# A change to a kernel

A Trainium2 kernel in raw Bass. Each change is traced through the code before it is run; then its result is given, and at the end why.

## The inputs

From the reference program:

~~~python
D_MODEL = 2048
BATCH = 1
SEQ = 256
DEPTH = 1
CHUNK = 64
Q_BLOCK = 128
FOX_HEADS = 8
FOX_HEAD_DIM = 128
DIFF_HEADS = 8
DIFF_QK_DIM = 64
DIFF_HEAD_DIM = 2 * DIFF_QK_DIM
ROPE_DIM = DIFF_QK_DIM // 4
ROPE_THETA = 500000.0
D_FF = 5504
CONV_WIDTH = 3
EPS = 1e-6
NEG_INF = -1e30
FOX_W = FOX_HEADS * FOX_HEAD_DIM
DIFF_W = DIFF_HEADS * DIFF_HEAD_DIM
MIX_W = FOX_W + DIFF_W
IN_COLS = 3 * FOX_W + FOX_HEADS + 3 * DIFF_W
kernel_name = "hybrid_fox_diffattn_convffn"
_drawn_inputs = setup_inputs
def setup_inputs(seed: int = 0) -> dict:
    key = jax.random.key(seed)
    ks = jax.random.split(key, 20)
    f32 = jnp.float32
    nrm = lambda k, shape, s: jax.random.normal(k, shape, f32) * s
    gain = lambda k, shape: 1.0 + 0.02 * jax.random.normal(k, shape, f32)
    return {
        "x": jax.random.normal(ks[0], (BATCH, SEQ, D_MODEL), f32),
        "norm1_g": gain(ks[1], (DEPTH, D_MODEL)),
        "w_in": nrm(ks[2], (DEPTH, D_MODEL, IN_COLS), D_MODEL ** -0.5),
        "b_forget": 3.0 + 0.5 * jax.random.normal(ks[3], (DEPTH, FOX_HEADS), f32),
        "fox_q_g": gain(ks[4], (DEPTH, FOX_HEAD_DIM)),
        "fox_k_g": gain(ks[5], (DEPTH, FOX_HEAD_DIM)),
        "diff_q_g": gain(ks[6], (DEPTH, DIFF_QK_DIM)),
        "diff_k_g": gain(ks[7], (DEPTH, DIFF_QK_DIM)),
        "lam_q1": nrm(ks[8], (DEPTH, DIFF_QK_DIM), 0.1),
        "lam_k1": nrm(ks[9], (DEPTH, DIFF_QK_DIM), 0.1),
        "lam_q2": nrm(ks[10], (DEPTH, DIFF_QK_DIM), 0.1),
        "lam_k2": nrm(ks[11], (DEPTH, DIFF_QK_DIM), 0.1),
        "diff_subln_g": gain(ks[12], (DEPTH, DIFF_HEAD_DIM)),
        "w_out": nrm(ks[13], (DEPTH, MIX_W, D_MODEL), MIX_W ** -0.5),
        "norm2_g": gain(ks[14], (DEPTH, D_MODEL)),
        "w_up": nrm(ks[15], (DEPTH, D_MODEL, 2 * D_FF), D_MODEL ** -0.5),
        "conv_w": nrm(ks[16], (DEPTH, CONV_WIDTH, 2 * D_FF), CONV_WIDTH ** -0.5),
        "conv_b": nrm(ks[17], (DEPTH, 2 * D_FF), 0.02),
        "w_down": nrm(ks[18], (DEPTH, D_FF, D_MODEL), D_FF ** -0.5),
    }
def setup_inputs(seed=0):
    import zlib
    import numpy as np
    out = dict(_drawn_inputs(seed))
    spreads = {}
    factors = {'norm1_g': 2.754,
     'fox_q_g': 8.0,
     'fox_k_g': 8.0,
     'diff_q_g': 4.749,
     'diff_k_g': 5.14,
     'lam_k1': 8.0,
     'lam_q2': 8.0,
     'diff_subln_g': 5.8,
     'norm2_g': 4.179,
     'conv_b': 4.385}
    for name, (base, spread) in spreads.items():
        noise = np.random.default_rng([zlib.crc32(name.encode()), seed]).standard_normal(out[name].shape)
        drawn = base * np.exp(spread * noise) if base else spread * noise
        out[name] = __import__('jax').numpy.asarray(drawn.astype(out[name].dtype))
    for name, factor in factors.items():
        out[name] = (out[name] * factor).astype(out[name].dtype)
    return out
~~~

## The kernel

This version passes the check below. Parts that the changes do not touch are left out, as marked.

~~~python
from contextlib import ExitStack
import numpy as np
import concourse.bass as bass
from concourse import mybir
F32 = mybir.dt.float32
F32R = mybir.dt.float32r
ALU = mybir.AluOpType
ACT = mybir.ActivationFunctionType
AX_X = mybir.AxisListType.X
P = 128
S, D, F = 256, 2048, 5504
H = 8
HD = 128
HEADS = 2 * H
M = S // P
KT = D // P
FT = F // P
QKV = 3 * HD
CHUNK, ROPE_HALF, DQK = 64, 8, 64
EPS = 1e-6
NEG = -1e30
LAMBDA_INIT = 0.2
RING = 4
# ... lines 24 to 30 stand in the diff
FULL = FT // BATCH
LAST = FT - FULL * BATCH
# ... lines 33 to 40 left out
BLOCK = 512
HALF = BLOCK // 2
OUT_BLOCKS = D // BLOCK
TILES = BLOCK // P
BLOCKS = [(m, blk) for blk in range(2) for m in range(M)]
SROW = P + S
TW = 8 * 4 * ROPE_HALF
C_TRIG, C_ID, C_DM, C_FM, C_END = np.cumsum([0, 8 * ROPE_HALF, P, SROW, SROW]).tolist()
# ... lines 49 to 52 left out
B_T, B_S, B_O = 4, 5, 7
UP_BANKS = [[0, 1, 2, 3], [4, 5, 6, 7]]
PAIR = [(h, b) for b in range(3) for h in (0, 1)] + [(0, 3)] + [(h, c - h) for c in range(4, 8) for h in (0, 1)] + [(1, 7)]
# ... lines 56 to 72 stand in the diff
        def sem(name):
            return ctx.enter_context(nc.semaphore(name))
        ps = ctx.enter_context(nc.psum_tensor("ps", [P, 8 * 512], F32))
        raw = sb("raw", RING * PW)
        w_hi = sb("w_hi", RING * PW, F32R)
        w_lo = sb("w_lo", RING * PW, F32R)
# ... lines 79 to 88 left out
        xs = sb("xs", KT * 2 * S, F32R, stack=up_in)
        with ExitStack() as att:
            def sa(name, cols, dt=F32, parts=P):
                return sb(name, cols, dt, parts, att)
            with ExitStack() as early:
                raw_ahead = sb("raw_ahead", AHEAD * W0, stack=early)
            mixed = sa("mixed", KT * 2 * S, F32R)
# ... lines 96 to 117 left out
            r1 = sa("r1", M)
# ... lines 119 to 123 left out
            sg = sa("sg", 1)
            with ExitStack() as early:
                xtok = sb("xtok", M * D, stack=early)
            cbc = sa("cbc", H * S)
            s_sb = sa("s_sb", 2 * SROW)
# ... lines 129 to 135 stand in the diff
        a_s = sb("a_s", RING * 2 * S, F32R, stack=hidden)
        ut, utT = [sb(n, M * 2 * UW, stack=hidden) for n in ("ut", "utT")]
# ... lines 138 to 148 left out
        w_first, hi_first, lo_first = sem("w_first"), sem("hi_first"), sem("lo_first")
        chunk_ready, fox_landed, fox_ready = sem("chunk_ready"), sem("fox_landed"), sem("fox_ready")
        r1_in, r1_ln, r1_guess, r1_sq, r1_half = [sem("r1_" + n) for n in ("in", "ln", "guess", "sq", "half")]
        rstd_in, rstd_ln, rstd_guess, rstd_sq = [sem("rstd_" + n) for n in ("in", "ln", "guess", "sq")]
        ors_in, ors_ln, ors_guess, ors_sq, ors_half = [sem("ors_" + n) for n in ("in", "ln", "guess", "sq", "half")]
        r2_in, r2_ln, r2_guess, r2_sq, r2_half = [sem("r2_" + n) for n in ("in", "ln", "guess", "sq", "half")]
        xhi_ready, xs_ready = sem("xhi_ready"), sem("xs_ready")
        xsum_done, xsum_added = sem("xsum_done"), sem("xsum_added")
        r1_ready, eps_ready = sem("r1_ready"), sem("eps_ready")
        hi_ready, split_done, piece_used = sem("hi_ready"), sem("split_done"), sem("piece_used")
# ... lines 159 to 163 left out
        p_turned, p_stored, p_landed, p_copied = sem("p_turned"), sem("p_stored"), sem("p_landed"), sem("p_copied")
        tp_done, qkT_ready, s_done = sem("tp_done"), sem("qkT_ready"), sem("s_done")
# ... lines 166 to 172 stand in the diff
        z_abs, z_ln = sem("z_abs"), sem("z_ln")
        head_bias, z_raw = sem("head_bias"), sem("z_raw")
# ... lines 175 to 182 left out
        def bank(b, lo=0, n=512):
            return ps[:, b * 512 + lo:b * 512 + lo + n]
        def f32(ap):
            return ap.bitcast(F32)
        def slot(t, s, n=PW, at=0):
            return t[:, s * PW + at:s * PW + at + n]
# ... lines 189 to 198 left out
        def tile(t, i, n=S, width=S, at=0):
            return t[:, bass.ds(i * width + at, n)]
        def weave(ap):
# ... lines 202 to 207 stand in the diff
            return ap.rearrange("p (j k) -> p k j", k=2)
        def down_bank(o, m, blk):
# ... lines 210 to 216 left out
        def x1_block(o, m, blk, at=0, n=BLOCK):
# ... lines 218 to 220 left out
        ident = const[:, C_ID:C_ID + P]
        block = ctx.enter_context(nc.Block())
        @block.sync
        def _(sp):
# ... lines 225 to 244 left out
            def in_pieces(i):
                for b in range(RING):
                    sp.wait_ge(split_done, i * RING + (b - RING + 1))
                    sp.dma_start(slot(raw, b, W1), win_d[bass.ds(i * (RING * P) + (b - 8) * P, P), :]
                                 ).then_inc(raw_landed[b], 16)
            def load_piece(g):
                sp.wait_ge(split_done, g - RING + 1)
                if g < IN_PIECES:
                    sp.dma_start(slot(raw, g % RING, W1), win_d[(g - 8) * P:(g - 7) * P, :]).then_inc(raw_landed[g % RING], 16)
# ... lines 254 to 256 left out
            def store_p(f):
                sp.wait_ge(p_turned, bounced(f))
                if f > P0:
                    sp.wait_ge(p_landed, 64 * bounced(f - 1))
                sp.dma_start(p_d, pdT[:]).then_inc(p_stored, 16)
            def read_p(f):
                sp.wait_ge(p_stored, 16 * bounced(f))
                if P0 < f <= H + 1:
                    sp.wait_ge(p_copied, bounced(f - 1))
                if f > H + 1:
                    sp.wait_ge(pv_done, f - 1)
# ... lines 268 to 273 stand in the diff
                    sp.wait_ge(xs_ready, KT)
                sp.dma_start(xT[:, c * PW:(c + 1) * PW], xtok_d[m][:, k * PW:(k + 1) * PW]).then_inc(x_again, 16)
            sp.dma_start(const[:, 0:C_EARLY], const_d[:, 0:C_EARLY]).then_inc(const_landed, 16)
            with sp.Fori(4, 2 * P0 + 2) as i:
                in_pieces(i)
            for f in range(P0, HEADS):
                for b in range(8):
# ... lines 281 to 289 stand in the diff
                        read_p(f)
# ... lines 291 to 301 left out
            def rest_pieces(first, stop, w):
                with sp.Fori(first // RING, stop // RING) as i:
                    for b in range(RING):
                        sp.wait_ge(split_done, i * RING + (b - RING + 1))
# ... lines 306 to 310 left out
            for g in range(ALL_PIECES // RING * RING, ALL_PIECES):
                sp.wait_ge(split_done, g - RING + 1)
# ... lines 313 to 326 left out
        def _(pe):
            def mm3_tokens(p, W, kt, s, k2):
                wh, wl = weave(slot(w_hi, s, W, k2 * W)), weave(slot(w_lo, s, W, k2 * W))
                for m in range(M):
                    o = bank(2 * p + m, 0, W)
                    xh = xs[:, kt * 2 * S + m * P:kt * 2 * S + (m + 1) * P]
                    xl = xs[:, kt * 2 * S + S + m * P:kt * 2 * S + S + (m + 1) * P]
# ... lines 334 to 346 left out
            def scores(f, kind):
                pe.wait_ge(qkT_ready, f)
                rows = [slice(0, P)] if kind == "fox" else [slice(c * DQK, (c + 1) * DQK) for c in range(2)]
                for qb in range(M):
                    for c, r in enumerate(rows):
                        w = (qb + 1) * P
                        last = pe.matmul(bank(B_S + c, qb * P, w), qkT[r, qb * P:(qb + 1) * P], qkT[r, S:S + w], start=True,
                                         stop=True, skip_group_check=True)
                last.then_inc(s_done, 1)
            def prob_transposes(f, kind):
                pe.wait_ge(p_ready, f)
                src = s_sb if kind == "fox" else pd
# ... lines 359 to 375 stand in the diff
                pe.matmul(bank(B_O, P, P), pT[:, P:S], v[0], start=False, stop=False, skip_group_check=True)
                pe.matmul(bank(B_O, P, P), pT[:, S:SROW], v[1], start=False, stop=True,
# ... lines 378 to 394 stand in the diff
                    last = pe.transpose(ps[0:H, B_T * 512 + m * P:B_T * 512 + (m + 1) * P],
                                        z[:, 5 * M * H + m * H:5 * M * H + (m + 1) * H], ident)
                last.then_inc(c_turned, 1)
            def attention_steps(f, p, kind, b, at):
                if b == at.get("turn"):
                    transposes(f, p, kind)
                if b == at["scores"]:
                    scores(f, kind)
# ... lines 403 to 409 stand in the diff
                    pe.wait_ge(evac_done, f * 4 - 4)
                for k2 in range(2):
                    last = mm3_tokens(par, QKV, 2 * b + k2, b % RING, k2)
                last.then_inc(piece_used, 1)
            def frame(f, par, kind, at=None, trail=False, forget=False, spill=False):
                for b in range(8):
                    projection(f, par, b)
                    if trail and b == TRAIL_AT["values"]:
# ... lines 418 to 425 stand in the diff
            pe.wait_ge(ones_set, 1)
# ... lines 427 to 438 stand in the diff
                last.then_inc(piece_used, 1)
            for b in range(8):
# ... lines 441 to 448 left out
                if b == 6:
                    pe.wait_ge(rowmax_done, 1)
                    scores(2, "diff")
                    prob_transposes(1, "diff")
                if b == 7:
# ... lines 454 to 472 stand in the diff
            frame(H + 2, 0, "fox", BLOCK_AT, spill=True)
            with pe.Fori(H // 2 + 1, H - 1) as i:
                frame(i * 2 + 1, 1, "fox", BLOCK_AT, spill=True)
                frame(i * 2 + 2, 0, "fox", BLOCK_AT, spill=True)
            frame(HEADS - 1, 1, "fox", BLOCK_AT, spill=True)
            def out_piece(blk, b):
                g = 8 * blk + b
                pe.wait_ge(split_done, OUT0 + g + 1)
                if b == 0 and blk < 2:
                    pe.wait_ge(evac_done, 4 * (HEADS - 1 + blk))
                for k2 in range(2):
                    kt = 2 * b + k2
                    if blk == 0 and kt >= KT - 2:
                        pe.wait_ge(mixlo_done, kt + 1)
                    wh, wl = [weave(slot(w, g % RING, BLOCK, k2 * BLOCK)) for w in (w_hi, w_lo)]
                    for m in range(M):
                        xh, xl = [tile(mixed, kt, P, 2 * S, m * S + h * P) for h in range(2)]
                        o = bank(2 * blk + m)
                        pe.matmul(o, xh, wh, start=(kt == 0), stop=False, skip_group_check=True)
                        pe.matmul(o, xh, wl, start=False, stop=False, skip_group_check=True)
                        last = pe.matmul(o, xl, wh, start=False, stop=(kt == KT - 1), skip_group_check=True)
# ... lines 494 to 504 stand in the diff
            def up_piece(nb, k, banks, w):
                pe.wait_ge(split_done, nb * KT + (UP0 + k + 1))
                for m in range(M):
                    xh, xl = [xs[:, k * 2 * S + m * S + h * P:k * 2 * S + m * S + (h + 1) * P] for h in range(2)]
                    for gv in range(2):
                        o = bank(banks[2 * m + gv], 0, w)
                        wh, wl = [weave(slot(t, k % RING, w, gv * w)) for t in (w_hi, w_lo)]
# ... lines 512 to 570 left out
        def _(act):
# ... lines 572 to 606 left out
            def move_qk(f, c):
# ... lines 608 to 610 left out
                src = qnT[32 * i:32 * (i + 1), :].rearrange("p (m n j t) -> p m n j t", m=M, n=2, j=4)[:, :, :, jj]
# ... lines 612 to 615 left out
            def exps(f, kind):
                act.wait_ge(negmax_done, f)
                for c in range(1 if kind == "fox" else 2):
                    for qb in range(2):
                        lo, n = c * SROW + qb * P, P * (1 + qb)
# ... lines 621 to 624 left out
            def copy_pT(f, unscaled=False):
                act.wait_ge(pt_done, pe_turned(f))
                if unscaled:
                    act.wait_ge(r1_ready, 1)
                    act.activation(pT[:, 0:S], bank(B_T, 0, S), ACT.Copy, scale=r1[:, 0:1])
# ... lines 630 to 647 stand in the diff
                    last = act.activation(osq[:, m * P:(m + 1) * P], bank(B_O, m * P, P), ACT.Square,
                                          accum_out=oss[:, m:m + 1])
                last.then_inc(osq_done, 1)
            def out_guess(f):
                guess_rsqrt(org[:], oms[:], ors_in, ors_ln, ors_guess, f)
            def attention_steps(f, kind, b, at):
                if b == at.get("turn"):
                    copy_qkT(f, kind)
                if b == at["scores"]:
                    exps(f, kind)
# ... lines 658 to 671 stand in the diff
                        act.activation(z[:, m * H:(m + 1) * H], z[:, m * H:(m + 1) * H], ACT.Copy,
                                       scale=r1[:, m:m + 1]).then_inc(z_evac, 1)
# ... lines 674 to 684 left out
            def frame(f, par, kind, next_kind, at=None, trail=False, last=False, forget=False, blocks=False, spill=False):
                for b in range(8):
                    if b == 7:
                        evacuate(f * 8 + 8, par, par)
                        if next_kind == "diff" or blocks:
                            head_norm(f + 1, next_kind)
# ... lines 691 to 696 stand in the diff
                        for c in range(*MOVES.get(b, (0, 0))):
                            move_qk(f, c)
                        if b == at["scores"]:
# ... lines 700 to 707 stand in the diff
                        forget_steps(b)
            def first_pair(g):
                h, b = PAIR[g]
                if g < HALVED:
                    half = (W1 if h else W0) // 2
                    for k in range(2):
# ... lines 714 to 719 left out
                        act.activation(slot(w_hi, g, half, k * half), slot(raw, g, half, k * half),
                                       ACT.Copy).then_inc(hi_ready if k else hi_first, 1)
# ... lines 722 to 728 left out
                act.activation(slot(w_hi, g % RING, w), first_raw(g, w), ACT.Copy).then_inc(hi_ready, 1)
# ... lines 730 to 747 left out
            for b in range(8):
                if b == 7:
                    exps(2, "diff")
# ... lines 751 to 761 left out
                    exps(1, "diff")
                    copy_qkT(2, "diff")
                if b == 6:
                    copy_pT(1, unscaled=True)
                if b == 7:
                    head_norm(3, "diff")
            for b in range(8):
# ... lines 769 to 790 stand in the diff
            frame(H + 1, 1, "fox", "fox", DIFF_AT, trail=True)
            frame(H + 2, 0, "fox", "fox", BLOCK_AT, blocks=True, spill=True)
            with act.Fori(H // 2 + 1, H - 1) as i:
                frame(i * 2 + 1, 1, "fox", "fox", BLOCK_AT, blocks=True, spill=True)
# ... lines 795 to 801 left out
            def move_x1(blk, c):
# ... lines 803 to 807 left out
                src = turned_block(blk)[32 * i:32 * (i + 1), :]
                src = src.rearrange("p (m n j t) -> p m n j t", m=M, n=TILES, j=4)[:, :, :, jj]
                dst = x1f[32 * jj:32 * (jj + 1), :].rearrange("p (n m t) -> p m n t", n=TILES, m=M)[:, :, :, 32 * i:32 * (i + 1)]
                act.activation(dst, src, ACT.Copy).then_inc(x1_moved, 1)
            def x1_hi(n):
                act.wait_ge(x1_moved, (n // TILES + 1) * 16)
                act.activation(part(tile(xs, n, 2 * S, 2 * S), 0), by_half(tile(x1f, n % TILES)), ACT.Copy,
                               scale=tile(vec, n, 1, 1, V_G2)).then_inc(x1hi_done, 1)
# ... lines 816 to 824 left out
            def out_split(g):
# ... lines 826 to 836 stand in the diff
                    x1_steps(blk - 1, b)
            def evacuate_up(pb, m, par, w):
                act.wait_ge(piece_used, pb * KT + (UP0 + KT))
                if not (isinstance(pb, int) and pb == 0):
                    act.wait_ge(u_turned, pb * 2)
                for gv in range(2):
                    at = (2 * m + gv) * w
                    act.activation(ut[:, at:at + w], bank(UP_BANKS[par][2 * m + gv], 0, w), ACT.Copy,
                                   scale=r2[:, m:m + 1]).then_inc(u_evac, 1)
            def move_up(pb, c, par, w):
# ... lines 847 to 853 left out
                src = utT[32 * i:32 * (i + 1), 0:2 * n * P].rearrange("p (m n j t) -> p m n j t", m=M, n=n, j=4)[:, :, :, jj]
                dst = uT[32 * jj:32 * (jj + 1), par * 2 * BATCH * UB:(par * 2 * BATCH + n) * UB].rearrange("p (n q) -> p n q", q=UB)
                dst = dst[:, :, 2:UB].rearrange("p n (m t) -> p m n t", m=M)[:, :, :, 32 * i:32 * (i + 1)]
                act.activation(dst, src, ACT.Copy).then_inc(u_moved, 1)
            def conv_tap2(pb, t, gate, par, tiles):
# ... lines 859 to 862 left out
                act.activation(conv_half(y2_t, t % 2, gate), pre_conv(par, t if gate else tiles + t, 2), ACT.Identity,
                               scale=tile(conv, i, 1, 8, off + 2), bias=tile(conv, i, 1, 8, off + 3)
# ... lines 865 to 946 left out
        def _(dve):
# ... lines 948 to 1027 left out
            def normalise(f, kind, first=False):
# ... lines 1029 to 1043 left out
                dve.scalar_tensor_tensor(out=rll[:], in0=lsum[:, 0:2], scalar=lams[:, 1:2], in1=rl[:, 2:4], op0=ALU.mult,
                                         op1=ALU.mult).then_inc(lrecip_done, 1)
                dve.wait_ge(lrecip_done, f)
                for qb in range(2):
                    lo, w = qb * P, P * (1 + qb)
# ... lines 1049 to 1052 left out
            def turn_p(f, kind):
                src = s_sb[:, 0:SROW] if kind == "fox" else pd[:]
                dve.wait_ge(p_ready, f)
                if not (isinstance(f, int) and f == P0):
                    dve.wait_ge(p_stored, f * 16 - 16 * P0)
                dve.transpose(pdT[:].rearrange("p (j s t) -> p j s t", j=4, s=3),
                              src.rearrange("p (s j t) -> p j s t", j=4, s=3)).then_inc(p_turned, 1)
            def out_stats(f):
                dve.wait_ge(osq_done, f)
                dve.scalar_tensor_tensor(out=oms[:], in0=oss[:], scalar=1.0 / HD, in1=tile(le, f % 2, M, M), op0=ALU.mult,
                                         op1=ALU.add).then_inc(ors_in, 1)
            def norm_o(f):
                newton(ors[:], oms[:], org[:], onm[:], ors_guess, f, ors_sq, ors_half, ors_done)
                dve.wait_ge(ors_done, f)
# ... lines 1067 to 1081 stand in the diff
                    dve.wait_ge(cbc_landed, 16)
                    dve.wait_ge(cq_landed, 16)
                for qb in range(2):
                    lo, w = qb * P, P * (1 + qb)
# ... lines 1086 to 1089 left out
                last.then_inc(head_bias, H + 1 if first else 1)
            def z_part(i):
                return z[:, i * M * H:(i + 1) * M * H]
            def before_split(f, kind, b, at, trail=False, p_blocks=False):
                if b == at["scores"]:
                    row_maxima(f, kind)
                if b == at["scores"] + 1:
# ... lines 1097 to 1113 stand in the diff
                                  None, ALU.mult)
                dve.scalar_tensor_tensor(out=qsc[:], in0=vec[:, V_DQ:V_DQ + 1], scalar=float(DQK) ** 0.5,
                                         in1=vec[:, V_DK:V_DK + 1], op0=ALU.mult, op1=ALU.mult).then_inc(gains_ready, 1)
                dve.tensor_scalar(sg[:], vec[:, V_SG:V_SG + 1], 1.0 - LAMBDA_INIT, None, ALU.mult)
# ... lines 1118 to 1122 left out
            def mean_square_x():
# ... lines 1124 to 1126 left out
                dve.tensor_scalar(rms_in[:], rms_in[:], 1.0 / D, EPS, ALU.mult, ALU.add).then_inc(r1_in, 1)
                dve.wait_ge(r1_in, 1)
                dve.tensor_scalar(eps_q[:], rms_in[:], DQK * EPS, None, ALU.mult).then_inc(eps_ready, 1)
            def rms_x():
                newton(r1[:], rms_in[:], r1g[:], nt1[:], r1_guess, 1, r1_sq, r1_half, r1_ready)
            def lam():
                dve.wait_ge(lam_exp, 1)
                dve.tensor_tensor(lams[:, 0:1], lams[:, 3:4], lams[:, 2:3], ALU.subtract).then_inc(par_step, 1)
# ... lines 1135 to 1144 left out
            def forget_log():
                dve.wait_ge(z_ln, 1)
                dve.tensor_tensor(z_part(5), z_part(4), z_part(0), ALU.subtract).then_inc(nlf_ready, 1)
# ... lines 1148 to 1158 left out
            def frame(f, p, kind, next_kind, at=None, trail=False, last=False, forget=False, turn=False, spill=False,
                      p_blocks=True):
                for b in range(8):
                    before_split(f, kind, b, at, trail, p_blocks)
                    if b == 7:
                        norm_stats(f + 1, next_kind)
                        if p_blocks and at is BLOCK_AT:
                            turn_p(f, kind)
                        norm_apply(f + 1, 1 - p, next_kind)
                    if forget and b == FORGET_AT["log"]:
                        forget_log()
# ... lines 1170 to 1175 stand in the diff
                    if forget:
                        forget_steps(b)
            def first_pair(g):
# ... lines 1179 to 1181 left out
                if g < HALVED:
                    half = (W1 if h else W0) // 2
                    for k in range(2):
                        if h == 0:
                            x_lo(2 * b + k)
                        dve.wait_ge(hi_ready if k else hi_first, g + 1)
                        dve.tensor_tensor(slot(w_lo, g, half, k * half), slot(raw, g, half, k * half),
                                          f32(slot(w_hi, g, half, k * half)),
                                          ALU.subtract).then_inc(split_done if k else lo_first, 1)
# ... lines 1191 to 1195 left out
                dve.wait_ge(hi_ready, g + 1)
                dve.tensor_tensor(slot(w_lo, g % RING, w), first_raw(g, w), f32(slot(w_hi, g % RING, w)),
                                  ALU.subtract).then_inc(split_done, 1)
# ... lines 1199 to 1214 left out
            for b in range(8):
                if b == 3:
                    row_maxima(1, "diff")
                if b == 5:
                    normalise(1, "diff", first=True)
                if b == 6:
                    dve.wait_ge(p_ready, 1)
                    row_maxima(2, "diff")
# ... lines 1223 to 1228 stand in the diff
                    norm_apply(2, 1, "diff")
                if b == 2:
                    lam()
                if b == 7:
# ... lines 1233 to 1247 stand in the diff
                if b == 0:
# ... lines 1249 to 1257 stand in the diff
            frame(H + 2, 1, "fox", "fox", BLOCK_AT, turn=True, spill=True)
# ... lines 1259 to 1265 stand in the diff
                    dve.wait_ge(x_again, 64)
                for m in range(M):
                    x1 = x1_block(0, m, blk)
                    dve.tensor_tensor(x1, bank(2 * blk + m), x1, ALU.add).then_inc(x1_done, 1)
# ... lines 1270 to 1275 left out
            def x1_lo(n):
                dve.wait_ge(x1hi_done, n + 1)
                xst = tile(xs, n, 2 * S, 2 * S)
                dve.scalar_tensor_tensor(out=part(xst, 1), in0=by_half(tile(x1f, n % TILES)), scalar=tile(vec, n, 1, 1, V_G2),
                                         in1=part(f32(xst), 0), op0=ALU.mult,
                                         op1=ALU.subtract).then_inc(h2_ready, 1)
# ... lines 1282 to 1287 left out
            def out_split(g):
                split_lo(OUT0 + g, g % RING)
# ... lines 1290 to 1296 stand in the diff
                for b in range(8):
# ... lines 1298 to 1307 left out
            def conv_taps(pb, t, gate, par, tiles):
# ... lines 1309 to 1311 left out
                dve.scalar_tensor_tensor(out=y1, in0=pre_conv(par, n, 1), scalar=tile(conv, i, 1, 8, c + 1),
                                         in1=y1, op0=ALU.mult, op1=ALU.add).then_inc(g_y1 if gate else v_y1, 1)
# ... lines 1314 to 1316 left out
                dve.scalar_tensor_tensor(out=y, in0=pre_conv(par, n, 0), scalar=tile(conv, i, 1, 8, c),
                                         in1=y1, op0=ALU.mult, op1=ALU.add).then_inc(g_y if gate else v_y, 1)
# ... lines 1319 to 1481 left out
    turn = 2 * ROPE_HALF
# ... lines 1483 to 1492 left out
    return dict(xT=f(xT), xtok=f(np.asarray(x)[0].reshape(M, P, D)), w0=f(head(0)), win=f(win), wrest=f(np.concatenate([wo, up, down])), const=f(const),
                row=f(row), vec=f(cw))
# ... lines 1495 to 1504 left out
~~~

## The check

Each version is built for the chip and then run in the instruction-level simulator with its race detector on. The run must end, and the outputs must be finite and agree with the reference within bounds. A version can fail by a data race, a semaphore race, a deadlock, NaN or inf, wrong values, a read of memory that it has not written, or a refusal by the build. The simulator fills memory that was never written with NaN and refuses most reads of bytes that still belong to an earlier tile. The race detector takes semaphore waits and drains, with what follows from them, as order. Queue order serves between TensorE's matmuls and transposes, except in the row-tile case below; on another engine it does not order a compute instruction's write after an earlier compute instruction's read, whatever the distance. It also counts as data races, when nothing orders them, two engines on one PSUM bank and 32-partition quadrant, reads included; two matmuls from different row tiles of one tiling mode into one bank and quadrant; and two Pool instructions in which different Q7 cores both read or both write the same 16 partitions, the cores being counted from each operand's start partition. A wait on an engine's compute instruction covers its earlier compute instructions. Most reads of SBUF or PSUM bytes last written under another tensor's name are refused, padding included.

## Change 1, to the kernel above

~~~diff
--- before.py
+++ after.py
@@ -24,7 +24,7 @@
 PW = 1024
 W0 = 2 * (QKV + H)
 W1 = 2 * QKV
-WARM_UP = 11
+WARM_UP = 7
 XW = 2 * S
 IN_PIECES = 8 * HEADS
 BATCH = 4
@@ -56,17 +56,19 @@
 X_BEFORE = (2, 4, 6, 7, 9, 11, 13)
 HALVED, AHEAD = 4, 8
 PAIR_END0 = PAIR.index((0, 7)) + 1
-P0, P_STOP = 4, HEADS - 1
+P0, P_STOP = 2, HEADS
 BLOCK_AT = dict(scores=5)
 MOVES = {1: (0, 5), 2: (5, 16)}
 DIFF_AT = dict(turn=2, scores=3)
-TRAIL_AT = dict(values=2, sums=2, norm=2, turn=4, hi=5, lo=6)
+TRAIL_AT = dict(copy=1, values=4, sums=4, stats=5, guess=6, norm=6, mix=5)
 CONV_TAIL = {11 + 3 * t: (FULL - 1, t, BATCH) for t in range(BATCH)} | {28 + 3 * t: (FULL, t, LAST) for t in range(LAST)}
 FORGET_AT = dict(scale=0, logits=0, exp=1, log=2, turn=3)
 OUT_AT = dict(turn=1, scores=2, probs=4, values=5)
+LAST_BLOCK_VALUES = 4
 def hybrid_layer_kernel(nc, xT_d, xtok_d, w0_d, win_d, wrest_d, const_d, row_d, vec_d, out_d):
     c_d = nc.dram_tensor("c_scratch", (H, S), F32, kind="Internal").ap()
     p_d = nc.dram_tensor("p_scratch", (P, SROW), F32, kind="Internal").ap()
+    o_d = nc.dram_tensor("o_scratch", (P, S), F32, kind="Internal").ap()
     with ExitStack() as ctx:
         def sb(name, cols, dt=F32, parts=P, stack=ctx):
             return stack.enter_context(nc.sbuf_tensor(name, [parts, cols], dt))
@@ -129,7 +131,7 @@
             pd, pdT, p_read = [sa(n, SROW) for n in ("pd", "pdT", "p_read")]
             pT = sa("pT", SROW)
             osq = sa("osq", S)
-            on = sa("on", S)
+            on, onT, o_read = [sa(n, S) for n in ("on", "onT", "o_read")]
             qkT = sa("qkT", 512)
             qnT = sa("qnT", 512)
         a_all = sb("a_all", FT * S, stack=hidden)
@@ -166,7 +168,8 @@
         rowmax_done, negmax_done, exp_done = sem("rowmax_done"), sem("negmax_done"), sem("exp_done")
         recip_done, lrecip_done, map2_done, p_ready = sem("recip_done"), sem("lrecip_done"), sem("map2_done"), sem("p_ready")
         pt_done, pT_ready, pv_done = sem("pt_done"), sem("pT_ready"), sem("pv_done")
-        osq_done, oturn_done, ors_done, onorm_done = sem("osq_done"), sem("oturn_done"), sem("ors_done"), sem("onorm_done")
+        osq_done, ors_done, onorm_done = sem("osq_done"), sem("ors_done"), sem("onorm_done")
+        o_turned, o_stored, o_landed = sem("o_turned"), sem("o_stored"), sem("o_landed")
         mixhi_done, mixlo_done = sem("mixhi_done"), sem("mixlo_done")
         par_step, lam_sums, lam_exp, lam_ready = sem("par_step"), sem("lam_sums"), sem("lam_exp"), sem("lam_ready")
         z_step, z_exp, nlf_ready, c_turned, c_ready = sem("z_step"), sem("z_exp"), sem("nlf_ready"), sem("c_turned"), sem("c_ready")
@@ -202,6 +205,10 @@
             return ap.rearrange("p (k q) -> p q k", k=2)
         def part(t, h):
             return t.rearrange("p (k h j) -> p h k j", k=2, h=2)[:, h]
+        def by_blocks(t, h):
+            return t.rearrange("p (k h i t) -> p h k i t", k=2, h=2, i=4)[:, h]
+        def landed_o():
+            return o_read[:].rearrange("p (i m t) -> p m i t", i=4, m=M)
         def by_half(ap):
             return ap.rearrange("p (k j) -> p k j", k=2)
         def by_parity(ap):
@@ -268,6 +275,18 @@
                 for j in range(4):
                     src = p_d[:, j * 3 * 32:(j + 1) * 3 * 32].rearrange("(i r) c -> r i c", i=4)
                     sp.dma_start(p_read[32 * j:32 * (j + 1), :].rearrange("r (i c) -> r i c", i=4), src).then_inc(p_landed, 16)
+            def store_o(f):
+                sp.wait_ge(o_turned, f)
+                if f > 1:
+                    sp.wait_ge(o_landed, 64 * (f - 1))
+                sp.dma_start(o_d, onT[:]).then_inc(o_stored, 16)
+            def read_o(f):
+                sp.wait_ge(o_stored, 16 * f)
+                if f > 1:
+                    sp.wait_ge(mixlo_done, f - 1)
+                for j in range(4):
+                    src = o_d[:, j * 64:(j + 1) * 64].rearrange("(i r) c -> r i c", i=4)
+                    sp.dma_start(o_read[32 * j:32 * (j + 1), :].rearrange("r (i c) -> r i c", i=4), src).then_inc(o_landed, 16)
             def load_x_again(c):
                 m, k = divmod(c, 2)
                 if c == 0:
@@ -281,9 +300,26 @@
                     load_piece(8 * (f + 1) + b)
                     if H + 2 <= f < H + 6 and b == 1:
                         load_x_again(f - (H + 2))
-                    if f <= H + 1 and b == 3:
+                    if f == 2 and b == 7:
+                        store_p(2)
+                    if f == 3:
+                        if b == 1:
+                            read_p(2)
+                        if b == 3:
+                            store_o(1)
+                        if b == 4:
+                            store_p(3)
+                        if b == 5:
+                            read_o(1)
+                        if b == 6:
+                            read_p(3)
+                    if 4 <= f <= H + 2 and b == 0:
+                        store_o(f - 2)
+                    if 4 <= f <= H + 2 and b == 2:
+                        read_o(f - 2)
+                    if 4 <= f <= H + 1 and b == 3:
                         store_p(f)
-                    if f <= H + 1 and b == 5:
+                    if 4 <= f <= H + 1 and b == 5:
                         read_p(f)
                     if H + 1 < f < P_STOP and b == 6:
                         store_p(f)
@@ -359,17 +395,17 @@
                 for i in range(3):
                     last = pe.transpose(bank(B_T, i * P, P), src[:, i * P:(i + 1) * P], ident)
                 last.then_inc(pt_done, 1)
-            def values(f, p, kind, first=False):
+            def values(f, p, kind, first=False, at=0):
                 if isinstance(f, int) and P0 <= f <= H:
                     pe.wait_ge(p_copied, bounced(f))
                 else:
                     pe.wait_ge(pT_ready, pe_turned(f))
-                if not first:
-                    pe.wait_ge(mixlo_done, f - 1)
+                if kind == "diff" and not first:
+                    pe.wait_ge(onorm_done, f - 1)
                 v = [qkv[:, (p * M + m) * QKV + 2 * HD:(p * M + m + 1) * QKV] for m in range(M)]
                 if kind == "fox":
-                    pe.matmul(bank(B_O, 0, S), v[0], pT[:, 0:S], start=True, stop=False, skip_group_check=True)
-                    pe.matmul(bank(B_O, P, P), v[1], pT[:, S:SROW], start=False, stop=True,
+                    pe.matmul(bank(B_O, at, S), v[0], pT[:, 0:S], start=True, stop=False, skip_group_check=True)
+                    pe.matmul(bank(B_O, at + P, P), v[1], pT[:, S:SROW], start=False, stop=True,
                               skip_group_check=True).then_inc(pv_done, 1)
                     return
                 pe.matmul(bank(B_O, 0, P), pT[:, 0:P], v[0], start=True, stop=True, skip_group_check=True)
@@ -378,17 +414,15 @@
                           skip_group_check=True).then_inc(pv_done, 1)
             def block_values(f, p):
                 pe.wait_ge(p_landed, f * 64 - 64 * (P0 - 1))
-                pe.wait_ge(mixlo_done, f - 1)
+                if isinstance(f, int) and f == H + 1:
+                    pe.wait_ge(onorm_done, H)
+                else:
+                    pe.wait_ge(mixlo_done, f - 1)
                 v = [qkv[:, (p * M + m) * QKV + 2 * HD:(p * M + m + 1) * QKV] for m in range(M)]
                 turned = p_read[:].rearrange("p (i s t) -> p s i t", i=4, s=3)
                 pe.matmul(bank(B_O, 0, S), v[0], turned[:, 0:2], start=True, stop=False, skip_group_check=True)
                 pe.matmul(bank(B_O, P, P), v[1], turned[:, 2], start=False, stop=True,
                           skip_group_check=True).then_inc(pv_done, 1)
-            def out_transposes(f):
-                pe.wait_ge(onorm_done, f)
-                for m in range(M):
-                    last = pe.transpose(bank(B_O, S + m * P, P), on[:, m * P:(m + 1) * P], ident)
-                last.then_inc(oturn_done, 1)
             def forget_turn():
                 pe.wait_ge(nlf_ready, 1)
                 for m in range(M):
@@ -403,7 +437,7 @@
                 if b == at.get("probs"):
                     prob_transposes(f, kind)
                 if b == at.get("values"):
-                    values(f, p, kind)
+                    values(f, p, kind, at=S)
             def projection(f, par, b):
                 pe.wait_ge(split_done, f * 8 + (b + 1))
                 if b == 0:
@@ -418,8 +452,6 @@
                         values(f - 1, par, "diff")
                     if spill and b == 5:
                         block_values(f - 1, par)
-                    if trail and b == TRAIL_AT["turn"]:
-                        out_transposes(f - 1)
                     attention_steps(f, 1 - par, kind, b, at)
                     if forget and b == FORGET_AT["turn"]:
                         forget_turn()
@@ -427,12 +459,27 @@
             scratch = bank(B_S + 1)
             for _ in range(WARM_UP):
                 pe.matmul(scratch, warm_r[:, 0:P], weave(warm_r[:]), start=True, stop=True, skip_group_check=True)
+            def high_parts_first(h, b, g, k2):
+                W, kt = QKV if h else QKV + H, 2 * b + k2
+                wh, wl = weave(slot(w_hi, g, W, k2 * W)), weave(slot(w_lo, g, W, k2 * W))
+                xh, xl = [[xs[:, kt * 2 * S + i * S + m * P:kt * 2 * S + i * S + (m + 1) * P] for m in range(M)] for i in range(2)]
+                pe.wait_ge(hi_ready if k2 else hi_first, g + 1)
+                pe.wait_ge(xhi_ready, kt + 1)
+                for m in range(M):
+                    pe.matmul(bank(2 * h + m, 0, W), xh[m], wh, start=(kt == 0), stop=False, skip_group_check=True)
+                pe.wait_ge(xs_ready, kt + 1)
+                for m in range(M):
+                    pe.matmul(bank(2 * h + m, 0, W), xl[m], wh, start=False, stop=False, skip_group_check=True)
+                pe.wait_ge(split_done if k2 else lo_first, g + 1)
+                for m in range(M):
+                    last = pe.matmul(bank(2 * h + m, 0, W), xh[m], wl, start=False, stop=False, skip_group_check=True)
+                return last
             for g, (h, b) in enumerate(PAIR):
                 for k2 in range(2):
-                    if g < HALVED and k2 == 0:
-                        pe.wait_ge(lo_first, g + 1)
-                    else:
-                        pe.wait_ge(split_done, g + 1)
+                    if g < HALVED:
+                        last = high_parts_first(h, b, g, k2)
+                        continue
+                    pe.wait_ge(split_done, g + 1)
                     if h == 0:
                         pe.wait_ge(xs_ready, 2 * b + k2 + 1)
                     last = mm3_tokens(h, QKV if h else QKV + H, 2 * b + k2, g % RING, k2)
@@ -454,19 +501,12 @@
                     values(1, 2, "diff", first=True)
             for b in range(8):
                 projection(3, 1, b)
-                if b == 0:
-                    prob_transposes(2, "diff")
                 if b == 3:
-                    out_transposes(1)
-                    pe.wait_ge(pT_ready, 2)
                     transposes(3, 0, "diff")
                 if b == 4:
+                    scores(3, "diff")
+                if b == 5:
                     values(2, 1, "diff")
-                    scores(3, "diff")
-                if b == 6:
-                    out_transposes(2)
-                if b == 7:
-                    prob_transposes(3, "diff")
             for f in range(4, H + 1):
                 frame(f, f % 2, "diff", DIFF_AT, trail=True, forget=f == 5)
             frame(H + 1, 1, "fox", DIFF_AT, trail=True)
@@ -494,11 +534,9 @@
                 last.then_inc(piece_used, 1)
             for b in range(8):
                 out_piece(0, b)
-                if b == 0:
-                    prob_transposes(HEADS - 1, "fox")
-                if b == 1:
-                    values(HEADS - 1, 0, "fox")
                 attention_steps(HEADS, 1, "fox", b, OUT_AT)
+                if b == LAST_BLOCK_VALUES:
+                    block_values(HEADS - 1, 0)
             for blk in range(1, OUT_BLOCKS):
                 for b in range(8):
                     out_piece(blk, b)
@@ -630,18 +668,23 @@
                     act.activation(pT[:, S:SROW], bank(B_T, S, P), ACT.Copy, scale=r1[:, 1:2]).then_inc(pT_ready, 1)
                     return
                 act.activation(pT[:], bank(B_T, 0, SROW), ACT.Copy).then_inc(pT_ready, 1)
-            def copy_p(f):
+            def copy_p(f, unscaled=False):
                 act.wait_ge(p_landed, 64 * bounced(f))
-                act.activation(pT[:].rearrange("p (s i t) -> p s i t", i=4, s=3),
-                               p_read[:].rearrange("p (i s t) -> p s i t", i=4, s=3), ACT.Copy).then_inc(p_copied, 1)
-            def mix_hi(f, kind):
-                act.wait_ge(pv_done if kind == "fox" else oturn_done, f)
+                to = pT[:].rearrange("p (s i t) -> p s i t", i=4, s=3)
+                landed = p_read[:].rearrange("p (i s t) -> p s i t", i=4, s=3)
+                if unscaled:
+                    act.activation(to[:, 0:2], landed[:, 0:2], ACT.Copy, scale=r1[:, 0:1])
+                    act.activation(to[:, 2], landed[:, 2], ACT.Copy, scale=r1[:, 1:2]).then_inc(p_copied, 1)
+                    return
+                act.activation(to, landed, ACT.Copy).then_inc(p_copied, 1)
+            def mix_hi(f, kind, at=0):
+                mxt = tile(mixed, f - 1, 2 * S, 2 * S)
                 if kind == "fox":
-                    src, scale = bank(B_O, 0, S), 1.0
-                else:
-                    src, scale = bank(B_O, S, S), sg[:]
-                act.activation(part(tile(mixed, f - 1, 2 * S, 2 * S), 0), by_half(src), ACT.Copy,
-                               scale=scale).then_inc(mixhi_done, 1)
+                    act.wait_ge(pv_done, f)
+                    act.activation(part(mxt, 0), by_half(bank(B_O, at, S)), ACT.Copy).then_inc(mixhi_done, 1)
+                    return
+                act.wait_ge(o_landed, 64 * f)
+                act.activation(by_blocks(mxt, 0), landed_o(), ACT.Copy, scale=sg[:]).then_inc(mixhi_done, 1)
             def out_sums(f):
                 act.wait_ge(pv_done, f)
                 for m in range(M):
@@ -658,14 +701,14 @@
                 if b == at.get("probs"):
                     copy_pT(f)
                 if b == at.get("values") and kind == "fox":
-                    mix_hi(f, kind)
+                    mix_hi(f, kind, S)
             def trailing_steps(f, b):
+                if b == TRAIL_AT["copy"]:
+                    copy_p(f - 1)
                 if b == TRAIL_AT["sums"]:
                     out_sums(f - 1)
-                if b == TRAIL_AT["norm"]:
+                if b == TRAIL_AT["guess"]:
                     out_guess(f - 1)
-                if b == TRAIL_AT["hi"]:
-                    mix_hi(f - 1, "diff")
             def forget_steps(b):
                 if b == FORGET_AT["scale"]:
                     for m in range(M):
@@ -691,6 +734,10 @@
                     split_next(f, b, PW if last and b >= 4 else W1)
                     if b == 7 and next_kind == "fox" and not blocks:
                         head_norm(f + 1, next_kind)
+                    if isinstance(f, int) and f == 4 and b == 1:
+                        mix_hi(1, "diff")
+                    if isinstance(f, int) and f <= H + 2 and b == TRAIL_AT["mix"]:
+                        mix_hi(f - 2, "diff")
                     if spill and b == 5:
                         mix_hi(f - 1, "fox")
                     if blocks:
@@ -700,8 +747,6 @@
                             exps(f, kind)
                     else:
                         attention_steps(f, kind, b, at)
-                    if trail and b == 0 and f > P0:
-                        copy_p(f - 1)
                     if trail:
                         trailing_steps(f, b)
                     if forget:
@@ -769,22 +814,20 @@
                 if b == 7:
                     evacuate(32, 1, 1)
                     head_norm(4, "diff")
-                    copy_pT(3)
                 split_next(3, b)
                 if b == 0:
                     out_sums(1)
                 if b == 1:
                     out_guess(1)
-                    copy_pT(2, unscaled=True)
                 if b == 3:
-                    mix_hi(1, "diff")
                     copy_qkT(3, "diff")
+                    copy_p(2, unscaled=True)
                 if b == 4:
-                    out_sums(2)
-                    out_guess(2)
                     exps(3, "diff")
                 if b == 5:
-                    mix_hi(2, "diff")
+                    out_sums(2)
+                if b == 6:
+                    out_guess(2)
             act.wait_ge(z_raw, 1)
             for f in range(4, H + 1):
                 frame(f, f % 2, "diff", "diff" if f < H else "fox", DIFF_AT, trail=True, forget=f == 5)
@@ -826,11 +869,9 @@
                 split_hi(OUT0 + g, g % RING, OUT0 // RING + 1 + g // RING)
             for b in range(8):
                 out_split(b + 4)
-                if b == 0:
-                    copy_pT(HEADS - 1)
-                if b == 1:
+                attention_steps(HEADS, "fox", b, OUT_AT)
+                if b == LAST_BLOCK_VALUES:
                     mix_hi(HEADS - 1, "fox")
-                attention_steps(HEADS, "fox", b, OUT_AT)
             for blk in range(1, OUT_BLOCKS):
                 for b in range(8):
                     out_split(8 * blk + b + 4)
@@ -1067,15 +1108,21 @@
                 for m in range(M):
                     last = dve.tensor_scalar(on[:, m * P:(m + 1) * P], bank(B_O, m * P, P), ors[:, m:m + 1], None, ALU.mult)
                 last.then_inc(onorm_done, 1)
-            def mix_lo(f, kind):
+            def turn_o(f):
+                dve.wait_ge(onorm_done, f)
+                if f > 1:
+                    dve.wait_ge(o_stored, 16 * (f - 1))
+                dve.transpose(onT[:].rearrange("p (j m t) -> p j m t", j=4, m=M),
+                              on[:].rearrange("p (m j t) -> p j m t", j=4, m=M)).then_inc(o_turned, 1)
+            def mix_lo(f, kind, at=0):
                 dve.wait_ge(mixhi_done, f)
                 mxt = tile(mixed, f - 1, 2 * S, 2 * S)
                 if kind == "fox":
-                    dve.tensor_tensor(part(mxt, 1), by_half(bank(B_O, 0, S)), part(f32(mxt), 0),
+                    dve.tensor_tensor(part(mxt, 1), by_half(bank(B_O, at, S)), part(f32(mxt), 0),
                                       ALU.subtract).then_inc(mixlo_done, 1)
                 else:
-                    dve.scalar_tensor_tensor(out=part(mxt, 1), in0=by_half(bank(B_O, S, S)), scalar=sg[:],
-                                             in1=part(f32(mxt), 0), op0=ALU.mult, op1=ALU.subtract).then_inc(mixlo_done, 1)
+                    dve.scalar_tensor_tensor(out=by_blocks(mxt, 1), in0=landed_o(), scalar=sg[:],
+                                             in1=by_blocks(f32(mxt), 0), op0=ALU.mult, op1=ALU.subtract).then_inc(mixlo_done, 1)
             def forget_bias(f):
                 first = isinstance(f, int) and f == H + 1
                 if first:
@@ -1097,17 +1144,16 @@
                     normalise(f, kind)
                     if p_blocks and at is not BLOCK_AT:
                         turn_p(f, kind)
-                if trail and b == TRAIL_AT["lo"]:
-                    mix_lo(f - 1, "diff")
             def after_split(f, kind, b, at, trail=False):
                 if kind == "fox" and b == 0:
                     forget_bias(f)
-                if trail and b == TRAIL_AT["sums"]:
+                if trail and b == TRAIL_AT["stats"]:
                     out_stats(f - 1)
                 if trail and b == TRAIL_AT["norm"]:
                     norm_o(f - 1)
+                    turn_o(f - 1)
                 if b == at.get("values") and kind == "fox":
-                    mix_lo(f, kind)
+                    mix_lo(f, kind, S)
             def parameters():
                 dve.wait_ge(row_landed, 16)
                 dve.tensor_scalar(row[:, R_BF - 4 * ROPE_HALF:R_BF], row[:, R_BF - 4 * ROPE_HALF:R_BF], float(DQK) ** 0.5,
@@ -1170,6 +1216,10 @@
                     split_next(f, b, PW if last and b >= 4 else W1)
                     if turn and b == 7:
                         turn_qk(f + 1, 1 - p)
+                    if isinstance(f, int) and f == 4 and b == 1:
+                        mix_lo(1, "diff")
+                    if isinstance(f, int) and f <= H + 2 and b == TRAIL_AT["mix"]:
+                        mix_lo(f - 2, "diff")
                     if spill and b == 5:
                         mix_lo(f - 1, "fox")
                     after_split(f, kind, b, at, trail)
@@ -1223,6 +1273,7 @@
                 if b == 7:
                     dve.wait_ge(pt_done, 1)
                     normalise(2, "diff")
+                    turn_p(2, "diff")
                     norm_stats(3, "diff")
                 split_next(2, b)
                 if b == 0:
@@ -1233,15 +1284,11 @@
                     norm_apply(3, 0, "diff")
             for b in range(8):
                 if b == 4:
-                    out_stats(2)
                     dve.wait_ge(p_ready, 2)
                     row_maxima(3, "diff")
-                    norm_o(2)
                 if b == 5:
-                    dve.wait_ge(pt_done, 2)
                     normalise(3, "diff")
-                if b == 6:
-                    mix_lo(2, "diff")
+                    turn_p(3, "diff")
                 if b == 7:
                     norm_stats(4, "diff")
                     norm_apply(4, 1, "diff")
@@ -1249,9 +1296,13 @@
                     out_stats(1)
                 if b == 1:
                     norm_o(1)
+                    turn_o(1)
                 split_next(3, b)
-                if b == 2:
-                    mix_lo(1, "diff")
+                if b == 5:
+                    out_stats(2)
+                if b == 6:
+                    norm_o(2)
+                    turn_o(2)
             for f in range(4, H + 1):
                 frame(f, 1 - f % 2, "diff", "diff" if f < H else "fox", DIFF_AT, trail=True, forget=f == 5)
             frame(H + 1, 0, "fox", "fox", DIFF_AT, trail=True, turn=True)
@@ -1259,7 +1310,7 @@
             with dve.Fori(H // 2 + 1, H - 1) as i:
                 frame(i * 2 + 1, 0, "fox", "fox", BLOCK_AT, turn=True, spill=True)
                 frame(i * 2 + 2, 1, "fox", "fox", BLOCK_AT, turn=True, spill=True)
-            frame(HEADS - 1, 0, "fox", "fox", BLOCK_AT, last=True, spill=True, p_blocks=False)
+            frame(HEADS - 1, 0, "fox", "fox", BLOCK_AT, last=True, spill=True)
             def x1_add(blk):
                 dve.wait_ge(piece_used, OUT0 + 8 * (blk + 1))
                 if blk == 0:
@@ -1290,7 +1341,7 @@
             for b in range(8):
                 before_split(HEADS, "fox", b, OUT_AT)
                 out_split(b + 4)
-                if b == 1:
+                if b == LAST_BLOCK_VALUES:
                     mix_lo(HEADS - 1, "fox")
                 after_split(HEADS, "fox", b, OUT_AT)
             for blk in range(1, OUT_BLOCKS):
~~~

### Trace

1. The hunks in order.
- Constants: `WARM_UP` 11→7. `P0, P_STOP` 4, 15 → 2, 16. `TRAIL_AT` is rewritten and `LAST_BLOCK_VALUES = 4` and DRAM `o_d` are added.
- Memory: `onT` and `o_read` are added, S fp32 columns each.
- Semaphores: `oturn_done` goes; `o_turned`, `o_stored` and `o_landed` come.
- Views: `by_blocks` and `landed_o`.
- Sync: `store_o` and `read_o`, plus new slots for the `p` and `o` bounces in f = 2, 3 and later.
- PE: `values` gets `at`, and its fox form loses the `mixlo_done` wait. `block_values` gets an `onorm_done` case. `out_transposes` goes. `high_parts_first` replaces the first four pairs. Frame 3 and the output block 0 are reordered.
- ACT: `copy_p(unscaled)`, and `mix_hi` from `o_read` or from bank 7 at `at`. Frames 3 and 4 on and output block 0 are reordered.
- DVE: `turn_o`, and `mix_lo` from `o_read` or `at`. Frames 2, 3 and later and output block 0 are reordered, and the last frame bounces p.

2. Layout of the o bounce. `turn_o` gives onT[32i+r, j, m, t] = on[32i+t, m, j, r]. `read_o` takes 64 columns for each j, so o_read[32j+r, i, m, t] = on[token 128m+32i+t, feature 32j+r]. `landed_o` gives (m, i, t), and `by_blocks` gives (k, i, t) over 2·2·4·32 = 512 columns with h chosen. The shapes are 2×4×32 on both sides and the order matches `part`. Four 32-partition reads fill all of `o_read` before `o_landed` reaches 64f, so nothing unwritten is read.

3. Can head 2's bounce deadlock? DVE does `turn_p(2, "diff")` in frame 2 at b=7, before `split_next(2, 7)`. Sync does `load_piece(31)`, which needs split_done 28, then `store_p(2)`. `read_p(2)` follows in f=3, b=1, after `load_piece(33)`, which needs 30. ACT's `copy_p(2, unscaled=True)` sits at b=3, after its split work there. `turn_p(3)` at b=5 waits p_stored 48−32 = 16, supplied by `store_p(2)`. `read_p(3)` at b=6 waits `p_copied` for head 2, supplied at b=3. Taking `bounced(f)` as f−P0+1 (its line is left out), every count is met.

4. Is pT overwritten too early by `copy_p(2)`? `values(1)` reads pT; ACT has passed `act.wait_ge(pv_done, 1)` in `out_sums(1)` at b=0. The scales are r1[:, 0] for key block 0 (segments 0 and 1) and r1[:, 1] for segment 2, as in `copy_pT`. That is right.

5. The removed `dve.wait_ge(pt_done, 2)` guarded pd against `normalise(3)`. The reader is now `turn_p(2)` on DVE itself, and queue order does not order that write after the read. But the split after `turn_p(2)` feeds PE in frame 3, whose `piece_used` frees the ring for ACT's later hi split, which DVE's own split waits for. Reading `split_next` as four pieces ahead (as `out_split(b + 4)` shows for its own), that loop is passed by b=3, before b=5.

6. o bounce order. `store_o(1)` at sync f=3, b=3 needs `turn_o(1)` from DVE b=1. `read_o(1)` comes at b=5. `turn_o(2)` at b=6 waits o_stored 16. In f=4, `read_o(2)` at b=2 waits mixlo_done 1, given by `mix_lo(1)` at frame 4, b=1, whose o_landed 64 came from f=3. Head 8 is mixed in frame 10 at b=5, just before `mix_lo(9)`, so `mixlo_done` remains in head order.

7. Bank 7 for the diff heads. `values(f)` waits `onorm_done, f - 1`. `norm_o` is the last reader of bank 7, and it follows ACT's squares through the stats. Diff mixing now reads SBUF only. `block_values(9)` waits onorm_done 8, and later ones wait mixlo_done f−1. These are ordered.

8. `high_parts_first`: for g=0..3 it waits `hi_first` or `hi_ready`, then `xhi_ready`, `xs_ready`, and the lo counts. The three products are xh·wh, xl·wh and xh·wl, with `start` only on the first at kt=0. The four banks 2h+m are separate. Sound.

9. The DVE `scalar_tensor_tensor` in `mix_lo` now reads a three-dimensional free pattern (m step 32, i step 64, t step 1). Is that legal in this instruction? The Trainium skill does not say how many dimensions this instruction's operands take, so the question remains open.

10. Output block 0 on PE, with `OUT_AT` probs=4 and values=5. At b=4: `out_piece(0, 4)`, `prob_transposes(16)`, then `block_values(15, 0)`, writing bank 7 columns 0..255 after p_landed 960−64 = 896 (14 heads, 2 to 15) and mixlo_done 14. At b=5: `out_piece(0, 5)`, then `values(16, …, at=S)`, writing bank 7 columns 256..511 across all partitions.

11. What reads bank 7 then? ACT at b=4 runs `attention_steps`, which includes `copy_pT(16)`, and only afterwards `mix_hi(HEADS - 1, "fox")`, reading `bank(B_O, 0, S)`. DVE at b=4 runs `mix_lo(15)`, also reading that bank. Does anything hold `values(16)` behind these reads? Its waits are `pe.wait_ge(pT_ready, pe_turned(f))` and, under `if kind == "diff" and not first`, nothing for fox. The former `mixlo_done, f - 1` wait, which would have been 15, is gone.

12. Indirect order. The pT_ready increment comes from `copy_pT(16)`, issued before `mix_hi(15)` on ACT, so it does not cover that read. `copy_pT(16)` depends on `prob_transposes(16)`, hence on p_ready 16 from DVE's b=3 `normalise`, before `mix_lo(15)`. `out_piece(0, 5)` waits split_done OUT0+6, supplied by `out_split(5)` at b=1. Its `mixlo_done` wait applies only for kt ≥ 14, that is b=7. No path leads from either read to the b=5 matmuls.

13. Would disjoint columns save it? Bank and quadrant are what count: the Trainium skill's PSUM page states that a TensorE write and a ScalarE or VectorE read of one bank and quadrant collide even at disjoint columns. `at=S` separates bytes but not banks.

14. The other direction is ordered: `mix_hi(16)` waits pv_done 16 and `mix_lo(16)` follows `mixhi_done`.

15. Weighing: the missing order between `values(16)` and the two reads for head 15 exists on every schedule as far as semaphores go. The open dimension question of step 9 would be met earlier, at the build, but no line establishes it. The early and middle frames appear sound. The forecast is a data race on PSUM bank 7 in output block 0.

Verdict before the run: it fails with a data race (chance of passing: 12 in 100).

### Result

The version was refused by the build.

~~~text
AssertionError: scalar_tensor_tensor: in0 lowers to [[256, 128], [32, 2], [64, 4], [1, 32]], which has 3 free dimensions of more than one element; the compiler back end takes at most two besides the partition dimension (contiguous dimensions merge: slice or rearrange the operand so that they do, or issue one scalar_tensor_tensor per outer index) (the compiler back end: "ScalarTensorTensor instruction requires 2D or 3D inputs")
  line 987, in hybrid_layer_kernel: @block.vector
  line 1307, in _: frame(f, 1 - f % 2, "diff", "diff" if f < H else "fox", DIFF_AT, trail=True, forget=f == 5)
  line 1220, in frame: mix_lo(1, "diff")
  line 1124, in mix_lo: dve.scalar_tensor_tensor(out=by_blocks(mxt, 1), in0=landed_o(), scalar=sg[:],
~~~

## Trying a fix

The message confirms what step 9 left open. It gives `in0` of the vector `scalar_tensor_tensor` as [32, 2], [64, 4], [1, 32]: the m, i and t dimensions of `landed_o()`. None merges with its neighbour, so three free dimensions stand where two are allowed. The change set this off by giving `mix_lo` that view of `o_read`. One instruction for each m leaves i and t, the form the message itself proposes, and keeps the bounce. No other printed `scalar_tensor_tensor` takes `landed_o()`. Steps 11 and 12 found a separate fault that the refusal hid: `values(16)` writes bank 7 without waiting for head 15's readers. The change dropped the fox wait on `mixlo_done`; only that wait has to return, because `mix_lo(15)` follows `mix_hi(15)` through `mixhi_done`.

~~~diff
--- before.py
+++ after.py
@@ -403,4 +403,6 @@
                 if kind == "diff" and not first:
                     pe.wait_ge(onorm_done, f - 1)
+                elif kind == "fox":
+                    pe.wait_ge(mixlo_done, f - 1)
                 v = [qkv[:, (p * M + m) * QKV + 2 * HD:(p * M + m + 1) * QKV] for m in range(M)]
                 if kind == "fox":
@@ -1122,6 +1124,8 @@
                                       ALU.subtract).then_inc(mixlo_done, 1)
                 else:
-                    dve.scalar_tensor_tensor(out=by_blocks(mxt, 1), in0=landed_o(), scalar=sg[:],
-                                             in1=by_blocks(f32(mxt), 0), op0=ALU.mult, op1=ALU.subtract).then_inc(mixlo_done, 1)
+                    for m in range(M):
+                        last = dve.scalar_tensor_tensor(out=by_blocks(mxt, 1)[:, m], in0=landed_o()[:, m], scalar=sg[:],
+                                                        in1=by_blocks(f32(mxt), 0)[:, m], op0=ALU.mult, op1=ALU.subtract)
+                    last.then_inc(mixlo_done, 1)
             def forget_bias(f):
                 first = isinstance(f, int) and f == H + 1
~~~

Each half has free dimensions 4 and 32, and the single increment on the last half keeps `mixlo_done` at one per head. The restored wait asks for 15, which `mix_lo(15)` gives at b=4 after `block_values(15, 0)`, already issued by PE, so no cycle forms. No memory is added. The remaining risk is a hidden fault in the reordered bounces or in left-out lines such as `bounced`. A pass is more likely than not. Chance of passing: 80 in 100.

The patched version passed the check.

The run confirms that one instruction for each m gets past the refusal, and that the patched version passes the check; it was not run on a chip. The split cures the fault and keeps the bounce. The restored wait had no run of its own, so its need is read from the code. It gives up the overlap of `values(16)` with head 15's reads. The order in which `read_o` fills `o_read` is another possible place to mend, which was not tried.

## Why change 1 failed

The message supplies the rule: `scalar_tensor_tensor` takes at most two free dimensions of more than one element, counted after contiguous ones merge. `by_blocks(mxt, 1)` is within it, because its i and t merge into a run of 128. The earlier kernel read `by_half(bank(B_O, S, S))`, whose halves are contiguous and gave no third dimension.

On a chip. The build refuses this version, so no program exists and nothing reaches a chip.

The trace in hindsight. Step 9 stood at the fault. It wrote "m step 32, i step 64, t step 1", then left the question open, and step 15 discounted it: "no line establishes it". The printed code does show that this operand cannot merge, while the replaced operands `by_half(...)` and `part(...)` have at most two free dimensions. That contrast should have raised a build refusal above a fault met only in the simulator. Step 15 was also false in saying that the early and middle frames appear sound, since the refused call is in the frame for f = 4, and its forecast of a data race named the wrong kind of failure.

Steps 11 to 13 named a second fault on bank 7. No run reached it, because the failing version was never simulated and the patched version has the wait on `mixlo_done` back. The printed waits support it as a likely race. The counts in steps 3, 10 and 12 recount correctly.

To carry over. When a `scalar_tensor_tensor` operand is given a different view, write out its step and count list, merge contiguous dimensions, and confirm that at most two free dimensions of more than one element remain. Do this before ranking any fault that needs a run.
